# A change to a kernel

A Trainium2 kernel in raw Bass for eight cores. Each change is traced through the code before it is run; then its result is given, and at the end why.

## The reference

~~~python
import jax, jax.numpy as jnp
from jax import lax
import numpy as np
D_MODEL = 1024
BATCH = 8
SEQ = 4096
DEPTH = 1
MLSTM_HEADS = 4
MLSTM_DIM = D_MODEL
MLSTM_HEAD_DIM = MLSTM_DIM // MLSTM_HEADS
MLSTM_CHUNK = 64
CONV_WIDTH = 3
SGU_DIM = D_MODEL
SGU_GROUPS = 8
SGU_GROUP_DIM = SGU_DIM // SGU_GROUPS
SGU_CHUNK = 128
FF_DIM = 4 * D_MODEL
N_BRANCH = 2
N_GATE_ROWS = 4
F_BIAS_LO = 3.0
F_BIAS_HI = 6.0
EPS = 1e-6
IN_SIZES = (2 * MLSTM_DIM, MLSTM_DIM, MLSTM_DIM, SGU_DIM, SGU_DIM, N_BRANCH * D_MODEL, N_GATE_ROWS * MLSTM_HEADS)
D_IN = 2 * MLSTM_DIM + MLSTM_DIM + MLSTM_DIM + SGU_DIM + SGU_DIM + N_BRANCH * D_MODEL + N_GATE_ROWS * MLSTM_HEADS
kernel_name = 'hybrid_mlstm_sgu_block'
def rmsnorm(x, g):
    xf = x.astype(jnp.float32)
    y = xf * lax.rsqrt(jnp.mean(xf * xf, axis=-1, keepdims=True) + EPS)
    return (y * g.astype(jnp.float32)).astype(x.dtype)
def layernorm(x, g, b):
    xf = x.astype(jnp.float32)
    mu = jnp.mean(xf, axis=-1, keepdims=True)
    var = jnp.mean(jnp.square(xf - mu), axis=-1, keepdims=True)
    y = (xf - mu) * lax.rsqrt(var + EPS) * g.astype(jnp.float32) + b.astype(jnp.float32)
    return y.astype(x.dtype)
def modulate(h, shift, scale):
    return h * (1 + scale[:, None, :]) + shift[:, None, :]
def centred_conv(x, w, b):
    pad = CONV_WIDTH // 2
    S = x.shape[1]
    xp = jnp.pad(x, ((0, 0), (pad, pad), (0, 0)))
    y = b
    for j in range(CONV_WIDTH):
        y = y + xp[:, j:j + S, :] * w[j]
    return y
def mlstm_scan(q, k, v, li, lf):
    B, H, S, dk = q.shape
    dv = v.shape[-1]
    L = MLSTM_CHUNK
    NC = S // L
    def chunks(a):
        return jnp.moveaxis(a.reshape((B, H, NC, L) + a.shape[3:]), 2, 0)
    mask = jnp.tril(jnp.ones((L, L), dtype=bool))
    def step(carry, xs):
        C, n, m = carry
        qc, kc, vc, lic, lfc = xs
        b = jnp.cumsum(lfc, axis=-1)
        bL = b[..., -1]
        Dm = b[..., :, None] - b[..., None, :] + lic[..., None, :]
        Dm = jnp.where(mask, Dm, -jnp.inf)
        inter = b + m[..., None]
        m_t = jnp.maximum(inter, jnp.max(Dm, axis=-1))
        w_inter = jnp.exp(inter - m_t)
        P = jnp.exp(Dm - m_t[..., None]) * jnp.einsum('bhtd,bhsd->bhts', qc, kc)
        num = w_inter[..., None] * jnp.einsum('bhtd,bhde->bhte', qc, C) + jnp.einsum('bhts,bhse->bhte', P, vc)
        den = w_inter * jnp.einsum('bhtd,bhd->bht', qc, n) + jnp.sum(P, axis=-1)
        h = num / jnp.maximum(jnp.abs(den), jnp.exp(-m_t))[..., None]
        g = bL[..., None] - b + lic
        m_new = jnp.maximum(bL + m, jnp.max(g, axis=-1))
        wk = jnp.exp(g - m_new[..., None])[..., None] * kc
        decay = jnp.exp(bL + m - m_new)
        C_new = decay[..., None, None] * C + jnp.einsum('bhsd,bhse->bhde', wk, vc)
        n_new = decay[..., None] * n + jnp.sum(wk, axis=-2)
        return (C_new, n_new, m_new), h
    init = (jnp.zeros((B, H, dk, dv), jnp.float32),
            jnp.zeros((B, H, dk), jnp.float32),
            jnp.zeros((B, H), jnp.float32))
    _, hs = lax.scan(step, init, (chunks(q), chunks(k), chunks(v), chunks(li), chunks(lf)))
    return jnp.moveaxis(hs, 0, 2).reshape(B, H, S, dv)
def mlstm_bidirectional(q, k, v, gates):
    fwd = mlstm_scan(q, k, v, gates[0], jax.nn.log_sigmoid(gates[1]))
    flip = lambda a: jnp.flip(a, axis=2)
    bwd = mlstm_scan(flip(q), flip(k), flip(v), flip(gates[2]), flip(jax.nn.log_sigmoid(gates[3])))
    return fwd + flip(bwd)
def spatial_gating(u, v, ln_g, ln_b, w_s, b_s):
    B, S, _ = v.shape
    NC = S // SGU_CHUNK
    vn = layernorm(v, ln_g, ln_b).reshape(B, NC, SGU_CHUNK, SGU_GROUPS, SGU_GROUP_DIM)
    s = jnp.einsum('gpq,bnqgc->bnpgc', w_s, vn) + b_s.T[None, None, :, :, None]
    return u * s.reshape(B, S, SGU_DIM)
def hybrid_layer(x, mod, norm1_g, norm2_g, w_in, b_if, conv_w, conv_b, mh_g,
                 ln_v_g, ln_v_b, w_s, b_s, w_out, w1, w2):
    B, S, _ = x.shape
    H, dh = MLSTM_HEADS, MLSTM_HEAD_DIM
    sh1, sc1, g1, sh2, sc2, g2 = jnp.split(mod, 6, axis=-1)
    h = modulate(rmsnorm(x, norm1_g), sh1, sc1)
    z = h @ w_in
    cuts = []
    acc = 0
    for sz in IN_SIZES[:-1]:
        acc += sz
        cuts.append(acc)
    qk, v_a, o_a, u_b, v_b, mg_pre, if_pre = jnp.split(z, cuts, axis=-1)
    qk = jax.nn.silu(centred_conv(qk, conv_w, conv_b))
    q_a, k_a = jnp.split(qk, 2, axis=-1)
    def heads(a):
        return a.reshape(B, S, H, dh).transpose(0, 2, 1, 3).astype(jnp.float32)
    qh = heads(q_a) * (dh ** -0.5)
    kh = heads(k_a)
    vh = heads(v_a)
    gates = (if_pre.reshape(B, S, N_GATE_ROWS, H) + b_if).transpose(2, 0, 3, 1).astype(jnp.float32)
    hA = mlstm_bidirectional(qh, kh, vh, gates)
    hA = hA * lax.rsqrt(jnp.mean(hA * hA, axis=-1, keepdims=True) + EPS)
    hA = hA.transpose(0, 2, 1, 3).reshape(B, S, MLSTM_DIM) * mh_g.astype(jnp.float32)
    y_a = hA.astype(x.dtype) * jax.nn.sigmoid(o_a)
    y_b = spatial_gating(jax.nn.gelu(u_b, approximate=False), jax.nn.gelu(v_b, approximate=False),
                         ln_v_g, ln_v_b, w_s, b_s)
    gate_a, gate_b = jnp.split(jax.nn.sigmoid(mg_pre), 2, axis=-1)
    mix = gate_a * y_a + gate_b * y_b
    x = x + g1[:, None, :] * (mix @ w_out)
    h2 = modulate(rmsnorm(x, norm2_g), sh2, sc2)
    x = x + g2[:, None, :] * (jnp.square(jax.nn.relu(h2 @ w1)) @ w2)
    return x
def setup_inputs(seed: int = 0) -> dict:
    key = jax.random.key(seed)
    ks = jax.random.split(key, 20)
    D = D_MODEL
    H = MLSTM_HEADS
    nrm = jax.random.normal
    f32 = jnp.float32
    x = nrm(ks[0], (BATCH, SEQ, D), f32)
    c = nrm(ks[1], (BATCH, D), f32)
    w_ada = nrm(ks[2], (DEPTH, D, 6 * D), f32) * (0.5 * D ** -0.5)
    b_ada = 0.01 * nrm(ks[3], (DEPTH, 6 * D), f32)
    norm1_g = 1.0 + 0.01 * nrm(ks[4], (DEPTH, D), f32)
    norm2_g = 1.0 + 0.01 * nrm(ks[5], (DEPTH, D), f32)
    w_in = nrm(ks[6], (DEPTH, D, D_IN), f32) * D ** -0.5
    f_lin = jnp.linspace(F_BIAS_LO, F_BIAS_HI, H, dtype=f32)
    zeros_h = jnp.zeros((H,), f32)
    b_if = jnp.stack([zeros_h, f_lin, zeros_h, f_lin])[None] + 0.1 * nrm(ks[7], (DEPTH, N_GATE_ROWS, H), f32)
    conv_w = nrm(ks[8], (DEPTH, CONV_WIDTH, 2 * MLSTM_DIM), f32) * CONV_WIDTH ** -0.5
    conv_b = 0.01 * nrm(ks[9], (DEPTH, 2 * MLSTM_DIM), f32)
    mh_g = 1.0 + 0.01 * nrm(ks[10], (DEPTH, MLSTM_DIM), f32)
    ln_v_g = 1.0 + 0.01 * nrm(ks[11], (DEPTH, SGU_DIM), f32)
    ln_v_b = 0.01 * nrm(ks[12], (DEPTH, SGU_DIM), f32)
    w_s = nrm(ks[13], (DEPTH, SGU_GROUPS, SGU_CHUNK, SGU_CHUNK), f32) * SGU_CHUNK ** -0.5
    b_s = 1.0 + 0.1 * nrm(ks[14], (DEPTH, SGU_GROUPS, SGU_CHUNK), f32)
    w_out = nrm(ks[15], (DEPTH, D, D), f32) * D ** -0.5
    w1 = nrm(ks[16], (DEPTH, D, FF_DIM), f32) * D ** -0.5
    w2 = nrm(ks[17], (DEPTH, FF_DIM, D), f32) * FF_DIM ** -0.5
    normf_g = 1.0 + 0.01 * nrm(ks[18], (D,), f32)
    return {'x': x, 'c': c, 'w_ada': w_ada, 'b_ada': b_ada, 'norm1_g': norm1_g, 'norm2_g': norm2_g,
            'w_in': w_in, 'b_if': b_if, 'conv_w': conv_w, 'conv_b': conv_b, 'mh_g': mh_g,
            'ln_v_g': ln_v_g, 'ln_v_b': ln_v_b, 'w_s': w_s, 'b_s': b_s, 'w_out': w_out,
            'w1': w1, 'w2': w2, 'normf_g': normf_g}
def reference(x, c, w_ada, b_ada, norm1_g, norm2_g, w_in, b_if, conv_w, conv_b, mh_g,
              ln_v_g, ln_v_b, w_s, b_s, w_out, w1, w2, normf_g):
    c_act = jax.nn.silu(c)
    for l in range(DEPTH):
        mod = c_act @ w_ada[l] + b_ada[l]
        x = hybrid_layer(x, mod, norm1_g[l], norm2_g[l], w_in[l], b_if[l], conv_w[l], conv_b[l],
                         mh_g[l], ln_v_g[l], ln_v_b[l], w_s[l], b_s[l], w_out[l], w1[l], w2[l])
    return rmsnorm(x, normf_g)
~~~

## The kernel

This version passes the check below. Parts that the changes do not touch are left out, as marked.

~~~python
import numpy as np
import ml_dtypes
from contextlib import ExitStack
import concourse.bass as bass
import concourse.mybir as mybir
from concourse.bass_utils import run_bass_kernel_spmd
F32 = mybir.dt.float32
BF16 = mybir.dt.bfloat16
ALU = mybir.AluOpType
AF = mybir.ActivationFunctionType
D = 1024
S = 4096
NT = 32
DIN = 8208
# ... lines 15 to 29 left out
class Op:
    __slots__ = ("eng", "fn", "deps", "gid", "seg", "signal", "dsem", "dval", "count", "occ", "lat",
                 "pos", "fin", "nrem", "succ", "rdy", "waits", "is_bar", "line", "soft", "_excl", "rank")
SYNC_LAT = 0.35
class Sched:
# ... lines 35 to 40 left out
        self.consts = []
    def R(self, *key):
        r = self.res.get(key)
        if r is None:
            r = Res(key)
            self.res[key] = r
        return r
    def op(self, eng, fn, reads=(), writes=(), dsem=None, occ=0.3, lat=None):
# ... lines 49 to 55 left out
        o.dsem = dsem
        o.dval = 0
        o.count = 0
        o.occ = occ
        o.lat = occ if lat is None else lat
# ... lines 61 to 69 left out
        def add(d, is_soft=False):
# ... lines 71 to 74 left out
        if excl:
            reads = [r for r in reads if r.name[0] != "bank"]
        if any(r.name[0] == "consts" for r in reads):
            reads = list(reads) + self.consts
# ... lines 79 to 91 left out
        writes = list(writes) + excl
        if dsem is not None:
            add(dsem.last, is_soft=True)
            dsem.n += 1
            o.dval = 16 * dsem.n
            dsem.last = o
# ... lines 98 to 108 left out
    def alias(self, old, new):
        prev = []
        for key in old:
            r = self.R(*key)
            prev += ([r.lw] if r.lw is not None else []) + r.rd
        prev = list({o.gid: o for o in prev}.values())
        for key in new:
            r = self.R(*key)
            assert r.lw is None and not r.rd, key
            r.rd = list(prev)
    def barrier(self):
        self.seg += 1
    def schedule(self):
# ... lines 122 to 127 left out
        for si, ops in enumerate(segs):
# ... lines 129 to 132 left out
            for o in ops:
                for d in o.deps:
                    d.succ.append(o)
            urgent = si in self.by_rank
            ready = {e: [] for e in ENGS}
            pend = {e: [] for e in ENGS}
            for o in ops:
                if o.nrem == 0:
                    heapq.heappush(pend[o.eng], (0.0, o.gid, o))
# ... lines 142 to 147 stand in the diff
                    if ready[e]:
                        st = free[e]
                    elif pend[e]:
                        st = max(pend[e][0][0], free[e])
                    else:
                        continue
                    if best is None or st < best[0]:
                        best = (st, e)
                st, e = best
                while pend[e] and pend[e][0][0] <= st + 1e-9:
                    rt, gid, o = heapq.heappop(pend[e])
                    heapq.heappush(ready[e], ((o.rank, gid, o) if urgent else (rt, gid, o)))
# ... lines 160 to 165 stand in the diff
                    lat = 0.0 if (sc.eng == o.eng and o.dsem is None) else SYNC_LAT
                    sc.rdy = max(sc.rdy, o.fin + lat)
                    sc.nrem -= 1
                    if sc.nrem == 0:
                        heapq.heappush(pend[sc.eng], (sc.rdy, sc.gid, sc))
            last_dma = {}
            for o in ops:
                if o.dsem is not None:
                    last_dma[o.dsem] = o
            bar = Op()
            bar.eng = "sp"; bar.fn = None; bar.gid = -1; bar.seg = si; bar.signal = False
            bar.dsem = None; bar.dval = 0; bar.count = 0; bar.is_bar = True
            bar.deps = [seg_order[e][-1] for e in ENGS if e != "sp" and seg_order[e]] + list(last_dma.values())
            seg_order["sp"].append(bar)
            if si + 1 < nseg:
                for e in ENGS:
                    if e != "sp":
                        b2 = Op()
                        b2.eng = e; b2.fn = None; b2.gid = -1; b2.seg = si; b2.signal = False
                        b2.dsem = None; b2.dval = 0; b2.count = 0; b2.is_bar = True
# ... lines 186 to 192 left out
        for e in ENGS:
            seen = {}
            for o in order[e]:
                need = {}
                for d in o.deps:
                    if d.gid in getattr(o, "soft", ()):
                        continue
                    if d.dsem is not None:
                        key, val = d.dsem, d.dval
# ... lines 202 to 210 left out
                for key, (val, d) in need.items():
                    seen[key] = val
                    if d.dsem is None:
                        d.signal = True
                    o.waits.append(d)
        for e in ENGS:
            c = 0
            for o in order[e]:
                if o.signal and o.dsem is None:
# ... lines 220 to 222 left out
def build_program(debug=False, stop_after=99):
    nc = bass.Bass("TRN2", target_bir_lowering=False)
    SCH = Sched()
    R = SCH.R
    def din(name, shape, dt=F32):
        return nc.dram_tensor(name, list(shape), dt, kind="ExternalInput").ap()
    x = din("x", [S, D])
    c_b = din("c_b", [128, 8])
    w_ada = din("w_ada", [D, 6 * D])
    b_ada = din("b_ada", [1, 6 * D])
    n1gb = din("n1gb", [128, D])
    n2gp = din("n2gp", [128, 8])
    w_in = din("w_in", [D, DIN])
    bifb = din("bifb", [128, 512])
    cwp = din("cwp", [128, 48])
    cbp = din("cbp", [128, 16])
    mhgb = din("mhgb", [128, D])
    lngb = din("lngb", [128, D])
    lnbb = din("lnbb", [128, D])
    wsT = din("wsT", [128, 1024])
    bsp = din("bsp", [128, 8])
# ... lines 244 to 247 left out
    cmask = din("cmask", [128, 640])
    identb = din("identb", [128, 128], BF16)
    out = nc.dram_tensor("out", [S, D], F32, kind="ExternalOutput").ap()
    sk = "ExternalOutput" if debug else "Internal"
    mod_d = nc.dram_tensor("mod_d", [6 * D], F32, kind=sk).ap()
    mix_d = nc.dram_tensor("mix_d", [S, D], BF16, kind=sk).ap()
    hf_d = [nc.dram_tensor(f"hf{j}_d", [S, 256], F32, kind=sk).ap() for j in range(2)]
    wq_d = [nc.dram_tensor(f"wq{j}_d", [128, 8, 768], BF16, kind=sk).ap() for j in range(4)]
    wg_d = [nc.dram_tensor(f"wg{j}_d", [128, 8, 512], BF16, kind=sk).ap() for j in range(4)]
# ... lines 257 to 261 left out
    with es:
        arena = es.enter_context(nc.sbuf_tensor("arena", [128, ARENA_WORDS], F32))
        ps_all = es.enter_context(nc.psum_tensor("ps", [128, 4096], F32))[:, :]
        banks = [ps_all[:, i * 512:(i + 1) * 512] for i in range(8)]
        esem = {e: es.enter_context(nc.semaphore(f"sem_{e}")) for e in ENGS}
        nsem = [0]
        def new_dsem():
            nsem[0] += 1
            return DSem(es.enter_context(nc.semaphore(f"dsem{nsem[0]}")))
        ptr = [0]
        def alloc(shape, dt=F32):
            n = 1
            for s_ in shape[1:]:
                n *= s_
            nb = n * (4 if dt == F32 else 2)
            nb = (nb + 31) // 32 * 32
            off = ptr[0]
            ptr[0] += nb
            assert (ptr[0] <= top[0] or off >= top[0]) and ptr[0] <= ARENA_WORDS * 4, ("arena overflow", ptr[0], top[0])
            ap = arena[:, off // 4:(off + nb) // 4]
            if dt != F32:
                ap = ap.bitcast(dt)
            ap = ap[:, 0:n]
            if len(shape) == 3:
                ap = ap.rearrange("p (a b) -> p a b", a=shape[1], b=shape[2])
            return ap
# ... lines 288 to 299 left out
        def bank_bf(i):
            return banks[i][:, :].bitcast(BF16)
        def PB(i):
            return R("bank", i)
# ... lines 304 to 307 left out
            return n
        def E(eng, fn, reads=(), writes=(), occ=0.3):
            return SCH.op(eng, fn, reads, writes, occ=occ)
        def DMA(q, o_ap, i_ap, reads, writes, sem, **kw):
            if q == "pool":
# ... lines 313 to 319 stand in the diff
                for (o_, l_, r_, st, sp) in items:
                    ins = e.matmul(o_, l_, r_, start=st, stop=sp)
                return ins
            t = 0.0
            for (o_, l_, r_, st, sp) in items:
                t += max(64, nfree(r_)) * 0.000417 * (4 if l_.dtype == F32 else 1) + 0.0025
            t /= share
            return SCH.op("pe", fn, reads, writes, occ=t, lat=t + 0.15)
# ... lines 328 to 335 left out
        def ACTF(o_, i_, func, reads, writes, eng="act", **kw):
            t = 0.17 + nfree(o_) * 0.000833 + (0.19 if "accum_out" in kw else 0.0)
            t += 0.093 * sum(not isinstance(kw.get(n_, 1.0), float) for n_ in ("scale", "bias"))
            return SCH.op("act", lambda e, o_=o_, i_=i_, func=func, kw=kw: e.activation(o_, i_, func, **kw),
                          reads, writes, occ=t)
# ... lines 341 to 349 left out
        def TT(eng, o_, a_, b_, op, reads, writes):
            return E(eng, lambda e, o_=o_, a_=a_, b_=b_, op=op: e.tensor_tensor(o_, a_, b_, op), reads, writes,
                     0.6 if op == ALU.pow else vcost(eng, o_))
        def STT(o_, a_, sc, b_, op0, op1, reads, writes):
            return E("dve", lambda e, o_=o_, a_=a_, sc=sc, b_=b_, op0=op0, op1=op1:
                     e.scalar_tensor_tensor(o_, a_, sc, b_, op0, op1), reads, writes, vcost("dve", o_))
        def RSTD(ve_ap, out_ap, r_in, r_out):
            return TT("pool", out_ap, ve_ap, neghalf[:, 0:1], ALU.pow, [r_in, RC], [r_out])
        RC = R("consts")
        ident = alloc([128, 128], BF16)
        neghalf = alloc([128, 8])
        n2gs = alloc([128, 8])
        base_ffn = ptr[0]
        cm = alloc([128, 640])
        maskF = cm[:, 0:128]
        maskB = cm[:, 128:256]
        ones = cm[:, 256:384]
        maskFq = cm[:, 384:512]
        maskBq = cm[:, 512:640]
        cB = alloc([128, 8])
        bifs = alloc([128, 512])
# ... lines 371 to 387 stand in the diff
        lgs = alloc([128, D])
        lbs = alloc([128, D])
        A1b = alloc([128, D])
        B1b = alloc([128, D])
        NXB = 3
        xb = [alloc([128, D]) for _ in range(NXB)]
        xsem = [new_dsem() for _ in range(NXB)]
        xh = [alloc([128, D], BF16) for _ in range(2)]
        ss = alloc([128, 64])
        st2 = alloc([128, 4 * 16])
        wg = alloc([128, 8, 16], BF16)
        cact = alloc([128, 8])
        bh = alloc([128, 8])
# ... lines 401 to 451 stand in the diff
            TS("dve", ss[:, 32 + i:33 + i], ss[:, i:i + 1], 1.0 / D, EPS, ALU.mult, ALU.add, [R("ss", i)], [R("ve", i)])
            RSTD(ss[:, 32 + i:33 + i], ss[:, i:i + 1], R("ve", i), R("rs", i))
        def norm1_b(i):
            k3, k2 = i % NXB, i % 2
            e = "dve" if i == 0 else "pool"
            ACTF(xb[k3], xb[k3], AF.Copy, [R("xb", k3), R("rs", i)], [R("xb", k3)], scale=ss[:, i:i + 1])
            TT(e, xb[k3], xb[k3], A1b, ALU.mult, [R("xb", k3), R("A1b")], [R("xb", k3)])
            TT(e, xh[k2], xb[k3], B1b, ALU.add, [R("xb", k3), R("B1b")], [R("xh", k2)])
        def norm1_t(i):
# ... lines 461 to 509 stand in the diff
                 for kc in range(8) for j in range(4)], [R("cact"), R("wst")], [PB(6)], share=3)
# ... lines 511 to 528 stand in the diff
        for i in range(NT):
            k = i % 2
            sb = (i % 4) * 16
            if i + 2 < NT:
# ... lines 533 to 539 stand in the diff
                cs = slice(hh * 512, (hh + 1) * 512)
                ACTF(gv[k][:, cs], banks[2 + hh][:, :], AF.Gelu, [PB(2 + hh)], [R("gv", k, hh)])
                E("dve", lambda e, o_=st2[:, sb + hh * 6:sb + hh * 6 + 6], i_=gv[k][:, cs]: e.bn_stats(o_, i_),
                  [R("gv", k, hh)], [R("st2", i % 4, hh)], 0.7)
            for hh in range(2):
                cs = slice(hh * 512, (hh + 1) * 512)
                ACTF(gu[k][:, cs], banks[hh][:, :], AF.Gelu, [PB(hh)], [R("gu", k, hh)])
# ... lines 547 to 566 left out
            for rnd in range(2):
                MMG([(banks[6][:, (g8 % 4) * 128:(g8 % 4 + 1) * 128], wss[:, g8, :], vn[k][:, g8 * 128:(g8 + 1) * 128],
                      True, True) for g8 in range(4 * rnd, 4 * rnd + 4)], [R("vn", k), R("wss")], [PB(6)])
                for g8 in range(4 * rnd, 4 * rnd + 4):
                    gs = slice(g8 * 128, (g8 + 1) * 128)
                    STT(gu[k][:, gs], banks[6][:, (g8 % 4) * 128:(g8 % 4 + 1) * 128], bh[:, g8:g8 + 1], gu[k][:, gs],
# ... lines 573 to 580 stand in the diff
        if stop_after <= 2:
            return finish(nc, SCH, esem, None)
        gsc = {nm: alloc([128, 128]) for nm in ["uF", "sF", "uB", "sB"]}
        wvi = alloc([128, 256])
        base_heads = ptr[0]
# ... lines 586 to 589 left out
        for (SPx, c0, key) in [(SPf, 4, "SPf"), (SPb, 12, "SPb")]:
# ... lines 591 to 609 left out
        SCH.barrier()
        if stop_after <= 2.2:
            return finish(nc, SCH, esem, None)
        SCH.by_rank.add(SCH.seg)
        ptr[0] = base_heads
# ... lines 615 to 621 left out
        wqkv = alloc([128, 8, 768], BF16)
        wqkv_sem = new_dsem()
        wog = alloc([128, 8, 512], BF16)
        wog_sem = new_dsem()
# ... lines 626 to 629 left out
        hfo_sem = [new_dsem() for _ in range(2)]
        hfi = [alloc([128, 256]) for _ in range(3)]
        hfi_sem = [new_dsem() for _ in range(3)]
# ... lines 633 to 636 left out
        mxo_sem = [new_dsem() for _ in range(2)]
        mhs = [alloc([128, 256]) for _ in range(2)]
        mhs_sem = [new_dsem() for _ in range(2)]
# ... lines 640 to 645 left out
        def load_qkv(h):
            DMA("sp", wqkv, wq_d[h], [R("wq_d", h, j) for j in range(3)], [R("wqkv")], wqkv_sem)
        def load_og(h):
            DMA("sp", wog, wg_d[h], [R("wg_d", h, j) for j in range(2)], [R("wog")], wog_sem)
            DMA("sp", mhs[h % 2], mhgb[:, h * 256:(h + 1) * 256], [], [R("mhs", h % 2)], mhs_sem[h % 2])
        free_slots = list(range(NS))
        slot_of = {}
        BQ = [0, 1]
        BV, BOG, BN, BD = 2, 3, {"F": 4, "B": 5}, 6
        qctr = [0]
        def conv_w(h, ct):
            return (0 if ct < 2 else 8) + h * 2 + (ct % 2)
# ... lines 658 to 664 stand in the diff
                cti = conv_w(h, ct)
                TS("dve", halo[:, ct, 1:8, 0], zz[:, ct, :, 0], cws[:, cti * 3:cti * 3 + 1], None, ALU.mult, None,
                   [PB(BV), RC], [R("halo", ct)])
                TS("dve", halo[:, ct, 0:7, 1], zz[:, ct, :, 1], cws[:, cti * 3 + 2:cti * 3 + 3], None, ALU.mult, None,
                   [PB(BV), RC], [R("halo", ct)])
        def prep_qk(h, b, ct):
            sl = slot_of[(h, b)]
            bk = BQ[qctr[0] % 2]
            a = qctr[0] % 3
            qctr[0] += 1
            cti = conv_w(h, ct)
# ... lines 676 to 682 stand in the diff
            STT(ac[:, 0:511], z[:, 1:512], cws[:, cti * 3 + 2:cti * 3 + 3], ac[:, 0:511], ALU.mult, ALU.add, [PB(bk), RA, RC], [RA])
            TT("dve", ac[:, 0:512:511], ac[:, 0:512:511], halo[:, ct, b, :], ALU.add, [RA, R("halo", ct)], [RA])
            if ct < 2:
                ACTF(qS[sl][:, ct, :], ac, AF.Silu, [RA, RC], [R("q", sl, ct)], bias=cbs[:, cti:cti + 1])
            else:
                ACTF(kTb[b % 2][:, ct - 2, :], ac, AF.Silu, [RA, RC], [R("kT", b % 2, ct - 2)], bias=cbs[:, cti:cti + 1])
        def prep_v(h, b, pr):
# ... lines 690 to 696 stand in the diff
            uF2 = gsc["uF"][:, i0 * 4 + h:i0 * 4 + h + 5:4]
            TT("dve", vS["F"][b % 2][:, 2 * pr:2 * pr + 2, 0:256], v3, uF2.unsqueeze(2).to_broadcast([128, 2, 256]), ALU.mult,
               [PB(BV), RGS], [R("v", "F", b % 2, pr)])
            for j in range(2):
                c_ = (i0 + j) * 4 + h
                ACTF(vS["B"][sl][:, 2 * pr + j, 0:256], banks[BV][:, j * 256:(j + 1) * 256], AF.Copy, [PB(BV), RGS],
                     [R("v", "B", sl, pr)], scale=gsc["uB"][:, c_:c_ + 1])
        def prep_s(h, b):
            sl = slot_of[(h, b)]
            c0 = 4 * b * 4 + h
# ... lines 707 to 775 left out
        def chunk_pair(hF, iF, hB, iB):
# ... lines 777 to 781 left out
            if hF is not None:
                recur("F", hF, iF)
            if hB is not None:
                bsl = slice(iB * 128, (iB + 1) * 128)
# ... lines 786 to 792 stand in the diff
                TS("dve" if hF is None else "pool", tg[k2], tg[k2], 0.5, 0.5, ALU.mult, ALU.add, [RT], [RT])
                TT("pool", y2[k2], tg[k2][:, 0:256], tg[k2][:, 256:512], ALU.mult, [RT], [R("y2", k2)])
                TT("pool", y2[k2], y2[k2], mhs[hB % 2], ALU.mult, [R("y2", k2), R("mhs", hB % 2)], [R("y2", k2)])
            aF = None if hF is None else iF * 4 + hF
            aB = None if hB is None else 128 + iB * 4 + hB
            if aF is None:
# ... lines 799 to 813 left out
            if hF is not None:
                fsl = slice(iF * 128, (iF + 1) * 128)
                ACTF(hfo[k2], banks[BN["F"]][:, 0:256], AF.Copy, [PB(BN["F"]), RSM], [R("hfo", k2)], scale=sml[:, so + 2:so + 3])
                DMA("sp", hf_d[hF % 2][fsl, :], hfo[k2], [R("hfo", k2)], [RHF(hF, iF)], hfo_sem[k2])
            if hB is not None:
                STT(hs[k2], banks[BN["B"]][:, 0:256], sml[:, so + 3:so + 4], hfi[k3], ALU.mult, ALU.add,
                    [PB(BN["B"]), RSM, R("hfi", k3)], [R("hs", k2)])
                RS2 = R("sq", t % NSM)
                ACTF(junk3, hs[k2], AF.Square, [R("hs", k2)], [R("junk3"), RS2], accum_out=sml[:, so + 4:so + 5])
                TS("pool", sml[:, so + 5:so + 6], sml[:, so + 4:so + 5], 1.0 / 256.0, EPS, ALU.mult, ALU.add, [RS2], [RS2])
                RSTD(sml[:, so + 5:so + 6], sml[:, so + 6:so + 7], RS2, RS2)
# ... lines 825 to 837 stand in the diff
            if 1 < hF:
                load_og(hF - 1)
            for k in range(8):
                nxt = hF * 8 + k + 1
                for m in range(4):
                    i = 4 * k + m
                    chunk_pair(hF if hF < 4 else None, i, hF - 1 if hF > 0 else None, NT - 1 - i)
                    if nxt < len(blocks):
# ... lines 846 to 854 stand in the diff
            return finish(nc, SCH, esem, None)
        SCH.by_rank.add(SCH.seg)
        ptr[0] = base_ffn
        top[0] = ARENA_WORDS * 4
        w1s = alloc([128, 64, 512], BF16).rearrange("p (c k) n -> p c k n", c=8)
        w2s = alloc([128, 32, D], BF16)
        wos = alloc([128, 16, 512], BF16).rearrange("p (c k) n -> p c k n", c=2)
        g1s = alloc([128, D])
        g2s = alloc([128, D])
        nfs = alloc([128, D])
        A2p = alloc([128, 8])
        B2p = alloc([128, 8])
        sm4 = alloc([128, 256])
        xg = [alloc([128, 2, D]) for _ in range(2)]
        xg_sem = [[new_dsem() for _ in range(2)] for _ in range(2)]
        mxi = [alloc([128, D], BF16) for _ in range(2)]
        mxi_sem = [new_dsem() for _ in range(2)]
        mai = alloc([128, D], BF16)
        mai_sem = new_dsem()
# ... lines 874 to 879 left out
        ob_sem = [new_dsem() for _ in range(2)]
        gsem = [new_dsem() for _ in range(5)]
        w1sem = [new_dsem() for _ in range(8)]
        w2sem = [new_dsem() for _ in range(8)]
        wosem = [new_dsem() for _ in range(2)]
        NG = S // 256
        out_ops = []
        def load_group(g):
            kg = g % 2
            for s_ in range(2):
                i = 2 * g + s_
                ts_ = slice(i * 128, (i + 1) * 128)
                DMA("sp", mxi[s_], mix_d[ts_, :], [RM(i)], [R("mxi", s_)], mxi_sem[s_])
                DMA("sp", mai, mixa_d[ts_, :], [R("mixa_d", i, hh_) for hh_ in range(4)], [R("mai")], mai_sem)
                DMA("sp", xg[kg][:, s_, :], x[ts_, :], [], [R("xg", kg, s_)], xg_sem[kg][s_])
# ... lines 895 to 918 left out
        def h2_ev(g, s_, kcs):
            kg = g % 2
            for kc in kcs:
                o_, i_ = h2T[kg][:, kc, s_ * 128:(s_ + 1) * 128], bank_bf(2)[:, kc * 128:(kc + 1) * 128]
# ... lines 923 to 949 left out
        def final(g):
            kg = g % 2
            for s_ in range(2):
# ... lines 953 to 960 left out
                ACTF(tf[s_], xg[kg][:, s_, :], AF.Square, [RX], rt + [R("s5", so)], accum_out=sm4[:, so + 3:so + 4])
                TS("dve", sm4[:, so + 4:so + 5], sm4[:, so + 3:so + 4], 1.0 / D, EPS, ALU.mult, ALU.add, [R("s5", so)], [R("v5", so)])
                RSTD(sm4[:, so + 4:so + 5], sm4[:, so + 5:so + 6], R("v5", so), R("r5", so))
                STT(tf[s_], xg[kg][:, s_, :], sm4[:, so + 5:so + 6], nfs, ALU.mult, ALU.mult,
                    [RX, R("r5", so), R("nfs")], rt)
                out_ops.append(DMA("sp", out[ts_, :], tf[s_], rt, [R("out", i)], ob_sem[s_]))
# ... lines 967 to 982 stand in the diff
                  10: [lambda: mix_out(g, 0, 0)], 11: [lambda: mix_out(g, 0, 1)],
                  12: [lambda: resid(g, 0), lambda: mix_out(g, 1, 0)], 13: [lambda: mix_out(g, 1, 1)],
                  17: [lambda: h2_tr(g, 0), lambda: resid(g, 1)], 23: [lambda: h2_tr(g, 1)]}
            for s_ in range(2):
                for kc in range(0, 8, 2):
                    st.setdefault(17 + 6 * s_ + kc // 2, []).append(lambda s_=s_, kc=kc: h2_ev(g, s_, [kc, kc + 1]))
# ... lines 989 to 1017 left out
        return finish(nc, SCH, esem, out_ops)
def finish(nc, SCH, esem, out_ops):
    order = SCH.schedule()
    def replay(e, h):
        for o in order[e]:
            for d in o.waits:
                if d.dsem is not None:
                    h.wait_ge(d.dsem.handle, d.dval)
# ... lines 1026 to 1032 left out
            if o.dsem is not None:
                ins.then_inc(o.dsem.handle, 16)
# ... lines 1035 to 1053 left out
def host_inputs(b, x, c, w_ada, b_ada, norm1_g, norm2_g, w_in, b_if, conv_w, conv_b, mh_g,
# ... lines 1055 to 1061 left out
    cm = np.concatenate([mF, mB, np.ones((128, 128), f), mF / 16.0, mB / 16.0], axis=1)
    cw = np.asarray(conv_w[0], f)
    cwp = np.ascontiguousarray(cw.reshape(3, 16, 128).transpose(2, 1, 0).reshape(128, 48))
    cbp = np.ascontiguousarray(np.asarray(conv_b[0], f).reshape(16, 128).T)
# ... lines 1066 to 1094 left out
~~~

## The check

Each version is built for the chip and then run in the instruction-level simulator with its race detector on. The run must end, and the outputs must be finite and agree with the reference within bounds. A version can fail by a data race, a semaphore race, a deadlock, NaN or inf, wrong values, a read of memory that it has not written, or a refusal by the build. The simulator fills memory that was never written with NaN and refuses most reads of bytes that still belong to an earlier tile. The race detector takes semaphore waits and drains, with what follows from them, as order. Queue order serves between TensorE's matmuls and transposes, except in the row-tile case below; on another engine it does not order a compute instruction's write after an earlier compute instruction's read, whatever the distance. It also counts as data races, when nothing orders them, two engines on one PSUM bank and 32-partition quadrant, reads included; two matmuls from different row tiles of one tiling mode into one bank and quadrant; and two Pool instructions in which different Q7 cores both read or both write the same 16 partitions, the cores being counted from each operand's start partition. A wait on an engine's compute instruction covers its earlier compute instructions. Most reads of SBUF or PSUM bytes last written under another tensor's name are refused, padding included.

## Change 1, to the kernel above

~~~diff
--- before.py
+++ after.py
@@ -142,6 +142,7 @@
             free = {e: 0.0 for e in ENGS}
             seg_order = {e: [] for e in ENGS}
             left = len(ops)
+            qfree = {"sp": 0.0, "pool": 0.0}
             while left:
                 best = None
                 for e in ENGS:
@@ -160,6 +161,9 @@
                 o = heapq.heappop(ready[e])[2]
                 free[e] = st + o.occ
                 o.fin = st + o.lat
+                if o.dsem is not None:
+                    qfree[e] = max(qfree[e], st + 1.0) + o.lat - 3.0
+                    o.fin = max(o.fin, qfree[e] + 2.0)
                 seg_order[e].append(o)
                 left -= 1
                 for sc in o.succ:
@@ -313,7 +317,7 @@
                 sem = new_dsem()
             nbytes = nfree(o_ap) * o_ap.shape[0] * (4 if o_ap.dtype == F32 else 2)
             return SCH.op(q, lambda e, o_ap=o_ap, i_ap=i_ap, kw=kw: e.dma_start(out=o_ap, in_=i_ap, **kw),
-                          reads, writes, dsem=sem, occ=0.4 if q == "sp" else 1.5, lat=3.0 + nbytes / (200e3 if q == 'sp' else 120e3))
+                          reads, writes, dsem=sem, occ=0.4 if q == "sp" else 1.5, lat=3.0 + nbytes / (280e3 if q == 'sp' else 100e3))
         def MMG(items, reads, writes, share=1):
             def fn(e, items=items):
                 ins = None
@@ -371,17 +375,21 @@
         cws = alloc([128, 48])
         cbs = alloc([128, 16])
         bss = alloc([128, 8])
-        for n, (dst, src) in enumerate([(ident, identb), (cm, cmask), (cB, c_b), (bifs, bifb), (cws, cwp), (cbs, cbp),
-                           (bss, bsp), (n2gs, n2gp)]):
-            SCH.consts.append(R("const", n))
-            DMA("sp", dst, src, [], [R("const", n)], new_dsem())
+        consts = [(cB, c_b), (cm, cmask), (ident, identb), (bifs, bifb), (bss, bsp), (cws, cwp), (cbs, cbp), (n2gs, n2gp)]
+        SCH.consts = [R("const", n) for n in range(len(consts))]
+        def load_const(n):
+            DMA("sp", consts[n][0], consts[n][1], [], [R("const", n)], new_dsem())
         E("pool", lambda e: e.memset(neghalf, -0.5), [], [RC])
-        hT = alloc([128, 8, S], BF16)
+        hT = alloc([128, 8 * S], BF16)
+        hT4 = hT.rearrange("p (b k n) -> p b k n", b=8, k=8)
+        def hTt(kc, i):
+            return hT4[:, i // 4, kc, (i % 4) * 128:(i % 4 + 1) * 128]
         base_persist = ptr[0]
         def RH(i):
             return R("hT", i)
         SCH.by_rank.add(SCH.seg)
-        RMOD = R("mod_d")
+        def RMOD(n):
+            return [R("mod_d", n + m, j) for m in range(2) for j in range(4)]
         G = alloc_top([128, 32, 16])
         wsgu = [alloc([128, 8, 512], BF16) for _ in range(6)]
         wss = alloc([128, 8, 128], BF16)
@@ -401,51 +409,63 @@
         bada = alloc([128, 512])
         row = alloc([128, 512])
         wst = alloc([128, 8, 512])
-        base_mod = ptr[0]
-        bsem = new_dsem()
-        msem = new_dsem()
         wasem = [new_dsem() for _ in range(8)]
-        wst2 = wst.rearrange("p a b -> p (a b)")
-        wad = [wsgu[4 + j].bitcast(F32).rearrange("p a b -> p (a b)") for j in range(2)]
-        wad += [wst2[:, 0:2048], wst2[:, 2048:4096]] + [alloc([128, 2048]) for _ in range(4)]
+        hst = [hT[:, j * 8192:(j + 1) * 8192].bitcast(F32) for j in range(1, 4)] + [wst.rearrange("p a b -> p (a b)")]
+        wad = [hst[j // 2][:, (j % 2) * 2048:(j % 2 + 1) * 2048] for j in range(8)]
         n1s = lgs
-        for j in range(4):
-            DMA("sp", bada[32 * j:32 * j + 1, :], b_ada[0:1, j * 512:(j + 1) * 512], [], [R("bada")], new_dsem())
-        ACTF(cact, cB, AF.Silu, [RC], [R("cact")])
+        DMA("pool", wss, wsT.rearrange("p (g q) -> p g q", g=8), [], [R("wss")], None)
+        DMA("pool", wg, w_in[:, 8192:8208].rearrange("(kc p) n -> p kc n", p=128), [], [R("wg")], None)
         def load_x(i):
             DMA("sp", xb[i % NXB], x[i * 128:(i + 1) * 128, :], [], [R("xb", i % NXB)], xsem[i % NXB])
+        load_const(0)
         for kc in range(8):
             DMA("sp", wad[kc], w_ada[kc * 128:(kc + 1) * 128, 0:2048], [], [R("wad", kc)], wasem[kc])
-            if kc == 1:
-                load_x(0)
-                DMA("sp", n1s, n1gb, [], [R("lgs")], msem)
-        load_x(1)
-        def p2_weight_loads():
-            for n, g in enumerate((2, 3, 0, 1, 4, 5)):
-                c0 = 4096 + g * 512 if g < 4 else 7168 + (g - 4) * 512
-                DMA("pool", wsgu[g], w_in[:, c0:c0 + 512].rearrange("(kc p) n -> p kc n", p=128),
-                    [R("wad", 4)] if n == 0 else [], [R("wsgu", g)], None)
-                if n == 2:
-                    DMA("pool", wss, wsT.rearrange("p (g q) -> p g q", g=8), [], [R("wss")], None)
-                    DMA("pool", wg, w_in[:, 8192:8208].rearrange("(kc p) n -> p kc n", p=128), [], [R("wg")], None)
+        load_const(1)
+        for j in range(4):
+            DMA("sp", bada[32 * j:32 * j + 1, :], b_ada[0:1, j * 512:(j + 1) * 512], [], [R("bada", j)], new_dsem())
+        load_x(0)
+        DMA("sp", n1s, n1gb, [], [R("lgs")], new_dsem())
+        load_const(2)
+        ACTF(cact, cB, AF.Silu, [R("const", 0)], [R("cact")])
         for kc in range(8):
             MMG([(banks[0][32 * j:32 * j + 1, 0:512], cact[:, kc:kc + 1], wad[kc][:, j * 512:(j + 1) * 512], kc == 0, kc == 7)
                  for j in range(4)], [R("cact"), R("wad", kc)], [PB(0)], share=3)
-            if kc == 4:
-                for j in range(2):
-                    SCH.alias([("wad", j)], [("wsgu", 4 + j)])
-                p2_weight_loads()
-        lnsem = new_dsem()
+        for j in range(4):
+            SCH.alias([("wad", 2 * j), ("wad", 2 * j + 1)], [("stg", j)])
+        stg_sem = [new_dsem() for _ in range(4)]
+        def load_wsgu(n):
+            g = (2, 3, 0, 1, 4, 5)[n]
+            b = n % 4
+            c0 = 4096 + g * 512 if g < 4 else 7168 + (g - 4) * 512
+            DMA("sp", hst[b].rearrange("p (k n) -> p k n", k=8), w_in[:, c0:c0 + 512].rearrange("(kc p) n -> p kc n", p=128),
+                [], [R("stg", b)], stg_sem[b])
+        for n in range(4):
+            load_wsgu(n)
+            if n == 0:
+                load_x(1)
+            if n == 2:
+                load_x(2)
+                for m in range(3, 8):
+                    load_const(m)
         for j in range(4):
             pr = slice(32 * j, 32 * j + 1)
-            TT("dve", row[pr, :], banks[0][pr, :], bada[pr, :], ALU.add, [PB(0), R("bada")], [R("row", j)])
-            MMG([(banks[1 + j][:, 0:512], ones[pr, 0:128], row[pr, :], True, True)], [R("row", j), RC], [PB(1 + j)])
+            TT("dve", row[pr, :], banks[0][pr, :], bada[pr, :], ALU.add, [PB(0), R("bada", j)], [R("row", j)])
+            MMG([(banks[1 + j][:, 0:512], ones[pr, 0:128], row[pr, :], True, True)], [R("row", j), R("const", 1)], [PB(1 + j)])
         for j in range(2):
             cs = slice(j * 512, (j + 1) * 512)
             ACTF(B1b[:, cs], banks[1 + j][:, :], AF.Copy, [PB(1 + j)], [R("B1b")])
             STT(A1b[:, cs], banks[3 + j][:, :], 1.0, n1s[:, cs], ALU.add, ALU.mult, [PB(3 + j), R("lgs")], [R("A1b")])
-        DMA("sp", lgs, lngb, [R("B1b"), R("A1b")], [R("lgs")], lnsem)
+        DMA("sp", lgs, lngb, [R("B1b"), R("A1b")], [R("lgs")], new_dsem())
         DMA("sp", lbs, lnbb, [], [R("lbs")], new_dsem())
+        def cast_group(n):
+            g = (2, 3, 0, 1, 4, 5)[n]
+            b = n % 4
+            for q in range(4):
+                o_, i_ = wsgu[g].rearrange("p k n -> p (k n)")[:, q * 1024:(q + 1) * 1024], hst[b][:, q * 1024:(q + 1) * 1024]
+                if q % 2:
+                    ACTF(o_, i_, AF.Copy, [R("stg", b)], [R("wsgu", g, q)])
+                else:
+                    E("dve", lambda e, o_=o_, i_=i_: e.tensor_copy(o_, i_), [R("stg", b)], [R("wsgu", g, q)], 0.75)
         def norm1_a(i):
             k3 = i % NXB
             ACTF(xh[i % 2], xb[k3], AF.Square, [R("xb", k3)], [R("xh", i % 2), R("ss", i)], accum_out=ss[:, i:i + 1])
@@ -461,49 +481,44 @@
             k2 = i % 2
             TRG([(bank_bf(7)[:, kc * 128:(kc + 1) * 128], xh[k2][:, kc * 128:(kc + 1) * 128]) for kc in range(8)],
                 [R("xh", k2), RC], [PB(7)])
-            ACTF(hT[:, :, i * 128:(i + 1) * 128], bank_bf(7).rearrange("p (a b) -> p a b", a=8, b=128), AF.Copy,
+            ACTF(hT4[:, i // 4, :, (i % 4) * 128:(i % 4 + 1) * 128], bank_bf(7).rearrange("p (a b) -> p a b", a=8, b=128), AF.Copy,
                  [PB(7)], [RH(i)])
         norm1_a(0)
-        load_x(2)
         norm1_a(1)
         norm1_b(0)
         norm1_t(0)
-        norm1_b(1)
-        norm1_t(1)
-        norm1_a(2)
-        load_x(3)
-        SCH.alias([("wad", kc) for kc in range(2, 8)],
-                  [("sg", k, hh) for k in range(2) for hh in range(2)] + [("gu", k, hh) for k in range(2) for hh in range(2)]
-                  + [("gv", k, hh) for k in range(2) for hh in range(2)] + [("vn", k) for k in range(2)]
-                  + [("mxb",), ("wst",)])
-        ptr[0] = base_mod
+        for n in range(6):
+            cast_group(n)
+            if n < 2:
+                load_wsgu(n + 4)
+            if n == 0:
+                norm1_b(1)
+                norm1_t(1)
+                norm1_a(2)
+                load_x(3)
+        SCH.alias([("stg", 0), ("stg", 1), ("stg", 2)], [("hT", i) for i in range(8, 32)])
+        SCH.alias([("stg", 3)], [("wst",)])
         gu = [alloc([128, D]) for _ in range(2)]
         gv = [alloc([128, D]) for _ in range(2)]
         sg = [alloc([128, D]) for _ in range(2)]
         vn = [alloc([128, D], BF16) for _ in range(2)]
-        mxb = [alloc([128, D], BF16)] * 2
-        mxb_sem = [new_dsem()] * 2
+        mxb_sem = [new_dsem() for _ in range(2)]
         TS("dve", wss, wss, 0.5, None, ALU.mult, None, [R("wss")], [R("wss")])
         TS("dve", bh, bss, 0.5, None, ALU.mult, None, [RC], [R("bh")])
-        precast = []
-        for h in range(4):
-            for j, c0 in enumerate((0, 1024, 2048)):
-                precast.append((wq_d[h][:, :, j * 256:(j + 1) * 256], c0 + h * 256, R("wq_d", h, j)))
-        for h in range(4):
-            for j, c0 in enumerate((3072, 6144)):
-                precast.append((wg_d[h][:, :, j * 256:(j + 1) * 256], c0 + h * 256, R("wg_d", h, j)))
-        def cast_weights(i):
-            if 8 <= i < 8 + len(precast):
-                dst, c0, rr = precast[i - 8]
-                DMA("pool", dst, w_in[:, c0:c0 + 256].rearrange("(kc p) n -> p kc n", p=128), [R("ss", i)], [rr], None)
+        def cast_piece(kind, h, j, after):
+            if kind == "q":
+                dst, c0, rr = wq_d[h][:, :, j * 256:(j + 1) * 256], (0, 1024, 2048)[j] + h * 256, R("wq_d", h, j)
+            else:
+                dst, c0, rr = wg_d[h][:, :, j * 256:(j + 1) * 256], (3072, 6144)[j] + h * 256, R("wg_d", h, j)
+            DMA("pool", dst, w_in[:, c0:c0 + 256].rearrange("(kc p) n -> p kc n", p=128), after, [rr], None)
         wst_sem = new_dsem()
-        b2sem = new_dsem()
-        rowsem = new_dsem()
+        b2sem = [new_dsem() for _ in range(4)]
+        rowsem = [new_dsem() for _ in range(4)]
         def mod_load(n):
             c0 = 2048 + n * 512
             DMA("sp", wst, w_ada[:, c0:c0 + 512].rearrange("(kc p) n -> p kc n", p=128), [R("ss", 3 + 3 * n)], [R("wst")], wst_sem)
             for j in range(4):
-                DMA("sp", bada[32 * j:32 * j + 1, 0:128], b_ada[0:1, c0 + j * 128:c0 + (j + 1) * 128], [], [R("bada")], b2sem)
+                DMA("sp", bada[32 * j:32 * j + 1, 0:128], b_ada[0:1, c0 + j * 128:c0 + (j + 1) * 128], [], [R("bada", j)], b2sem[j])
         def mod_part(n):
             c0 = 2048 + n * 512
             MMG([(banks[6][32 * j:32 * j + 1, 0:128], cact[:, kc:kc + 1], wst[:, kc, j * 128:(j + 1) * 128], kc == 0, kc == 7)
@@ -511,18 +526,18 @@
             for j in range(4):
                 pr = slice(32 * j, 32 * j + 1)
                 TT("dve", row[pr, 0:128], banks[6][pr, 0:128], bada[pr, 0:128], ALU.add,
-                   [PB(6), R("bada")], [R("row", j)])
+                   [PB(6), R("bada", j)], [R("row", j)])
                 DMA("sp", mod_d[c0 + j * 128:c0 + (j + 1) * 128].rearrange("(o n) -> o n", o=1), row[pr, 0:128],
-                    [R("row", j)], [RMOD], rowsem)
+                    [R("row", j)], [R("mod_d", n, j)], rowsem[j])
         def RM(i):
             return R("mix_d", i)
         RG = R("gates")
         def p2_proj(i):
             for g in (2, 3, 0, 1, 4, 5):
-                MMG([(banks[g][:, 0:512], hT[:, kc, i * 128:(i + 1) * 128], wsgu[g][:, kc, :],
-                      kc == 0, kc == 7) for kc in range(8)], [RH(i), R("wsgu", g)], [PB(g)])
+                MMG([(banks[g][:, 0:512], hTt(kc, i), wsgu[g][:, kc, :],
+                      kc == 0, kc == 7) for kc in range(8)], [RH(i)] + [R("wsgu", g, q) for q in range(4)], [PB(g)])
         def p2_gates(i):
-            MMG([(banks[6][:, 0:16], hT[:, kc, i * 128:(i + 1) * 128], wg[:, kc, :], kc == 0, kc == 7)
+            MMG([(banks[6][:, 0:16], hTt(kc, i), wg[:, kc, :], kc == 0, kc == 7)
                  for kc in range(8)], [RH(i), R("wg")], [PB(6)])
             TT("dve", G[:, i, :], banks[6][:, 0:16], bifs[:, i * 16:(i + 1) * 16], ALU.add, [PB(6), RC], [RG])
         p2_proj(0)
@@ -533,7 +548,8 @@
                 norm1_b(i + 2)
             if i + 3 < NT:
                 norm1_a(i + 3)
-                cast_weights(i + 3)
+                if 20 <= i < 23:
+                    cast_piece("q", 0, i - 20, [R("ss", i)])
             if i + 4 < NT:
                 load_x(i + 4)
             for hh in range(2):
@@ -573,8 +589,8 @@
                         ALU.add, ALU.mult, [PB(6), R("bh"), R("gu", k, g8 // 4)], [R("gu", k, g8 // 4)])
             ryb = [R("gu", k, 0), R("gu", k, 1)]
             rsg = [R("sg", k, 0), R("sg", k, 1)]
-            STT(mxb[k], sg[k], 1.0, gu[k], ALU.add, ALU.mult, ryb + rsg, [R("mxb")])
-            DMA("sp", mix_d[i * 128:(i + 1) * 128, :], mxb[k], [R("mxb")], [RM(i)], mxb_sem[k])
+            STT(vn[k], sg[k], 1.0, gu[k], ALU.add, ALU.mult, ryb + rsg, [R("vn", k)])
+            DMA("sp", mix_d[i * 128:(i + 1) * 128, :], vn[k], [R("vn", k)], [RM(i)], mxb_sem[k])
         SCH.barrier()
         ptr[0] = base_persist
         top[0] = ARENA_WORDS * 4
@@ -658,7 +674,7 @@
         def halo_part(h):
             for ct in range(4):
                 MMG([(banks[BV][:, ct * 14:(ct + 1) * 14].rearrange("p (b n) -> p b n", b=7), wqkv[:, kc, ct * 128:(ct + 1) * 128],
-                      hT[:, kc, 511:4095].rearrange("p (b n) -> p b n", n=512)[:, :, 0:2], kc == 0, kc == 7)
+                      hT[:, 511 + kc * 512:511 + kc * 512 + 28672].rearrange("p (b n) -> p b n", n=4096)[:, :, 0:3586:3585], kc == 0, kc == 7)
                      for kc in range(8)], [RH(i) for i in range(NT)] + [R("wqkv")], [PB(BV)])
             zz = banks[BV][:, 0:56].rearrange("p (c b n) -> p c b n", c=4, b=7)
             for ct in range(4):
@@ -676,7 +692,7 @@
             ac = acc[a]
             RA = R("acc", a)
             z = banks[bk]
-            MMG([(z[:, 0:512], wqkv[:, kc, ct * 128:(ct + 1) * 128], hT[:, kc, b * 512:(b + 1) * 512], kc == 0, kc == 7)
+            MMG([(z[:, 0:512], wqkv[:, kc, ct * 128:(ct + 1) * 128], hT4[:, b, kc, :], kc == 0, kc == 7)
                  for kc in range(8)], [RH(4 * b + j) for j in range(4)] + [R("wqkv")], [PB(bk)])
             ACTF(ac, z[:, 0:512], AF.Copy, [PB(bk), RC], [RA], scale=cws[:, cti * 3 + 1:cti * 3 + 2])
             STT(ac[:, 1:512], z[:, 0:511], cws[:, cti * 3:cti * 3 + 1], ac[:, 1:512], ALU.mult, ALU.add, [PB(bk), RA, RC], [RA])
@@ -690,7 +706,7 @@
             sl = slot_of[(h, b)]
             for j in range(2):
                 i = 4 * b + 2 * pr + j
-                MMG([(banks[BV][:, j * 256:(j + 1) * 256], hT[:, kc, i * 128:(i + 1) * 128], wqkv[:, kc, 512:768],
+                MMG([(banks[BV][:, j * 256:(j + 1) * 256], hTt(kc, i), wqkv[:, kc, 512:768],
                       kc == 0, kc == 7) for kc in range(8)], [RH(i), R("wqkv")], [PB(BV)])
             i0 = 4 * b + 2 * pr
             v3 = banks[BV].rearrange("p (a b) -> p a b", a=2)
@@ -786,7 +802,7 @@
                 k3 = t % 3
                 DMA("sp", hfi[k3], hf_d[hB % 2][bsl, :], [RHF(hB, iB)], [R("hfi", k3)], hfi_sem[k3])
                 recur("B", hB, iB)
-                MMG([(banks[BOG][:, 0:512], hT[:, kc, bsl], wog[:, kc, :], kc == 0, kc == 7) for kc in range(8)],
+                MMG([(banks[BOG][:, 0:512], hTt(kc, iB), wog[:, kc, :], kc == 0, kc == 7) for kc in range(8)],
                     [RH(iB), R("wog")], [PB(BOG)])
                 RT = R("tg", k2)
                 ACTF(tg[k2], banks[BOG][:, 0:512], AF.Tanh, [PB(BOG)], [RT], scale=0.5)
@@ -825,13 +841,14 @@
                 STT(mxo[k2], hs[k2], sml[:, so + 6:so + 7], y2[k2], ALU.mult, ALU.mult,
                     [R("hs", k2), RS2, R("y2", k2)], [R("mxo", k2)])
                 DMA("sp", mixa_d[bsl, hB * 256:(hB + 1) * 256], mxo[k2], [R("mxo", k2)], [R("mixa_d", iB, hB)], mxo_sem[k2])
+        pieces = [("g", 0, 0), ("g", 0, 1), ("q", 1, 0), ("q", 1, 1), ("q", 1, 2), ("q", 2, 0), ("q", 2, 1), ("q", 2, 2),
+                  ("g", 1, 0), ("g", 1, 1), ("q", 3, 0), ("q", 3, 1), ("q", 3, 2), ("g", 2, 0), ("g", 2, 1), ("g", 3, 0), ("g", 3, 1)]
         casts = [(wo_d[j], w_out[:, j * 512:(j + 1) * 512].rearrange("(kc p) n -> p kc n", p=128), R("wo_d", j))
                  for j in range(2)]
         for j in range(8):
             casts.append((w1_d[j], w1[:, j * 512:(j + 1) * 512].rearrange("(kc p) n -> p kc n", p=128), R("w1_d", j)))
             casts.append((w2_d[j], w2[j * 512:(j + 1) * 512, :].rearrange("(f p) n -> p f n", p=128), R("w2_d", j)))
         blocks = [(h, b) for h in range(4) for b in range(8)]
-        load_og(0)
         for m in range(4):
             prep_part(0, 0, m)
         for hF in range(5):
@@ -846,9 +863,14 @@
                         prep_part(blocks[nxt][0], blocks[nxt][1], m)
                 if hF > 0:
                     free_slots.append(slot_of[(hF - 1, 7 - k)])
-                if nxt >= 6 and nxt < 6 + len(casts):
-                    dst, src, rr = casts[nxt - 6]
-                    DMA("pool", dst, src, [R("P", "F", (nxt % 8) % 2)], [rr], None)
+                pace = [R("P", "F", (nxt % 8) % 2)]
+                for kind, h_, j_ in pieces[2 * nxt - 2:2 * nxt]:
+                    cast_piece(kind, h_, j_, pace)
+                if nxt == 5:
+                    load_og(0)
+                if nxt >= 10 and nxt < 10 + len(casts):
+                    dst, src, rr = casts[nxt - 10]
+                    DMA("pool", dst, src, pace, [rr], None)
         SCH.barrier()
         ptr[0] = 0
         if stop_after <= 3:
@@ -967,16 +989,16 @@
         load_group(0)
         DMA("sp", wos[:, 0], wo_d[0], [R("wo_d", 0)], [R("wos", 0)], wosem[0])
         DMA("sp", wos[:, 1], wo_d[1], [R("wo_d", 1)], [R("wos", 1)], wosem[1])
-        DMA("sp", g1s, mod_d[2048:3072].partition_broadcast(128), [RMOD], [R("g1s")], gsem[0])
-        DMA("sp", A2p, mod_d[4096:5120].rearrange("(c p) -> p c", p=128), [RMOD], [R("A2p")], gsem[1],
+        DMA("sp", g1s, mod_d[2048:3072].partition_broadcast(128), RMOD(0), [R("g1s")], gsem[0])
+        DMA("sp", A2p, mod_d[4096:5120].rearrange("(c p) -> p c", p=128), RMOD(4), [R("A2p")], gsem[1],
             allow_slow_non_contiguous=True)
-        DMA("sp", B2p, mod_d[3072:4096].rearrange("(c p) -> p c", p=128), [RMOD], [R("B2p")], gsem[2],
+        DMA("sp", B2p, mod_d[3072:4096].rearrange("(c p) -> p c", p=128), RMOD(2), [R("B2p")], gsem[2],
             allow_slow_non_contiguous=True)
         STT(A2p, A2p, 1.0, n2gs, ALU.add, ALU.mult, [R("A2p"), RC], [R("A2p")])
         for c in range(8):
             DMA("sp", w1s[:, c], w1_d[c], [R("w1_d", c)], [R("w1s", c)], w1sem[c])
             DMA("sp", w2s[:, 4 * c:4 * c + 4, :], w2_d[c], [R("w2_d", c)], [R("w2s", c)], w2sem[c])
-        DMA("sp", g2s, mod_d[5120:6144].partition_broadcast(128), [RMOD], [R("g2s")], gsem[3])
+        DMA("sp", g2s, mod_d[5120:6144].partition_broadcast(128), RMOD(6), [R("g2s")], gsem[3])
         DMA("sp", nfs, nfgb, [], [R("nfs")], gsem[4])
         def p4_steps(g):
             st = {1: [lambda: load_group(g)], 6: [lambda: mix_tr(g, 0)], 8: [lambda: mix_tr(g, 1)],
~~~

### Trace

1. Inventory, in diff order.
 - `schedule`: adds `qfree` and changes `o.fin` for DMAs. DMA `lat` constants change.
 - Constants: list reordered, DMAs deferred through `load_const`.
 - `hT`: becomes flat `[128, 8*S]` with view `hT4` (b, k, n). `RMOD` becomes a function.
 - Start of phase 2: `wad` moves into `hT` and `wst`. `wsgu` is loaded as fp32 into `hst[b]` under `R("stg", b)`, then cast to `R("wsgu", g, q)`.
 - `bada`, `b2sem` and `rowsem` are split by j. `mxb` is dropped for `vn[k]`, with two `mxb_sem`.
 - Casts of `wq_d`/`wg_d`: three pieces in phase 2, 17 in the heads phase. `load_og(0)` moves to `nxt == 5`, and `casts` starts at 10.
 - Users of `hT` (`halo_part`, `prep_qk`, `prep_v`, `BOG` matmul, gates) take new indices. Phase 4 reads `RMOD(n)`.

2. Scheduler. Can the model alter correctness? `qfree[e]` has keys "sp" and "pool". Every printed `DMA` uses one of those two. `o.fin` only feeds `sc.rdy`, and an op enters `pend` only when `nrem` is 0. The order remains a topological order of the dependency graph, soft edges included. Each engine's stream may differ, but waits are derived from `o.deps` afterwards. No cycle can come from this.

3. Constants. Does any op read one before its DMA has been recorded? `load_const` runs 0, then 1, then 2, then 3..7 inside `if n == 2`: all eight. Before the last of them come `ACTF(cact, cB, ...)`, reading `R("const", 0)`, and the `wad` matmuls, reading `cact`. The `ones` matmul reads `R("const", 1)`, and `ones` is in `cm`, entry 1. The first RC readers are in `norm1_a(0)` (RSTD), after all eight. `neghalf` is memset under RC as a write. Closed by the call order.

4. `hT` geometry. 8 blocks × 8 kc × 512 = 32768 = 8*S. `hTt(kc, i)` for i = 0 gives block 0, columns 0..127; i = 17 gives block 4, 128..255; i = 31 gives block 7, 384..511. The writer in `norm1_t` uses the same block and columns for all k, an `[128, 8, 128]` pattern matching the bank view. `prep_qk` reads `hT4[:, b, kc, :]`, tiles 4b..4b+3, matching its RH list.

5. Halo. The old positions are 511+512b and 512(b+1) for b = 0..6. In the new layout these are b*4096 + kc*512 + 511 and (b+1)*4096 + kc*512, a difference of 3585. The slice starts at 511 + kc*512 with 28672 = 7*4096 elements, and `0:3586:3585` gives indices 0 and 3585. For kc = 7 the slice ends at 4095 + 28672 = 32767, inside 32768. The pattern [4096, 7], [3585, 2] matches the output's b=7, n=2 and lies wholly in the free dimension. Values unchanged.

6. `hst` placement. `hT[:, j*8192:(j+1)*8192].bitcast(F32)` for j = 1..3 has 4096 fp32 words each, even element offsets, so 4-byte alignment holds. These are blocks 2..7, tiles 8..31. `hst[3]` is `wst`, 4096 words. `wad[7]` is `hst[3][:, 2048:4096]`. Do early writes of tiles 0 and 1 collide? They lie in block 0, elements 0..4095, below 8192.

7. Hand-over of those bytes.
 - wad to stg: `SCH.alias([("wad", 2*j), ("wad", 2*j+1)], [("stg", j)])` puts the DMAs and the matmuls into `stg`'s readers, so `load_wsgu(0)` waits for both matmuls of slot 0.
 - Loads 4 and 5 are emitted after `cast_group(0)` and `cast_group(1)`, whose readers they wait for. `stg_sem[0]` reaches 16, then 32, and the second increment cannot start before a cast has waited for the first.
 - stg to hT: the second alias comes after all six casts. `stg` 0 holds load 4 and its four casts, `stg` 1 load 5, `stg` 2 load 2. `hT` 8..31 have no earlier op, so the assertion holds. `norm1_t(8)` depends on casts on both ACT and DVE.
 - `stg` 3 goes to `wst`, first used by `mod_load`. Closed.

8. Cast contents. g comes from (2, 3, 0, 1, 4, 5)[n] in both load and cast, b = n % 4. Source order (k n) equals `wsgu`'s flattened (k n). Four quarters of 1024 cover 4096. ACT Copy and DVE `tensor_copy`, SBUF fp32 to SBUF bf16, are legal. The fp32 DMA on SP casts nothing, as the Trainium skill's DMA page demands of the hardware path. `p2_proj` reads all four q of every g.

9. Small semaphores. `b2sem[j]`: mod_load(n+1) writes `bada` j after the TT of n has read it, so the first increment is complete. `rowsem[j]`: the next TT into `row` j waits for the earlier DMA's read, and the next DMA follows that TT. `mxb_sem[k]`: tile i+2's writing of `vn[k]` waits for DMA i. `xsem`: load_x(2) is slot 2's first use; load_x(3) comes after `norm1_b(0)` in code order. `n1s` and `lngb` share `R("lgs")` and have their own semaphores.

10. `vn[k]` reused as output. Is it overwritten while the matmuls read it? Both `rnd` groups read `R("vn", k)` and are emitted before the STT that writes `R("vn", k)`. The layernorm lines writing `vn` are left out; the old alias list names the resource `("vn", k)`. bf16 into `mix_d` bf16 is as before.

11. Space. The old peak from `base_mod` was four fp32 [128, 2048], 32 KiB. The new one is gu, gv, sg at 8 KiB each plus vn 4 KiB, 28 KiB from the same point. `hT` keeps its 64 KiB. Semaphores: pool DMAs fall from 46 to 40, the others rise by ten, net four more. The printed ones total about 130, well below the 256 the Trainium skill's overview gives.

12. DRAM pieces. Does any load precede its producer in code order? Then no dependency of the load on its producer would exist. `pieces[2*nxt-2:2*nxt]`: nxt 1 gives g0; 2 gives q1 parts 0, 1; 3 gives q1 part 2, q2 part 0; 4 the rest of q2; 5 gives g1; 6 and 7 q3 and g2 part 0; 8 g2 part 1 and g3 part 0; 9 g3 part 1. 3 + 17 = 20, all. `load_og(0)` at nxt 5 follows g0; `load_og(1)` at hF = 2 (nxt 17) follows g1. `load_qkv(1)`'s call is left out, but it serves block 8, prepared at nxt = 8, and the single `wqkv` is still needed for blocks before it; q1 is in by nxt 3. q0 is cast at i = 20, 21, 22, before the barrier. `casts` has 18 entries at nxt 10..27, and nxt reaches 40.

13. `pace` only adds readers on `R("P", "F", ·)`. Later preps may wait for a DMA, which is slower but acyclic, since edges point to earlier ops.

14. `RMOD`. `mod_d` offset is 2048 + 512n: g1 is n 0, 1; B2p at 3072 n 2, 3; A2p at 4096 n 4, 5; g2 at 5120 n 6, 7. These match `RMOD(0)`, (2), (4), (6), and a barrier lies between anyway.

15. Weighing. No fault was met. The riskiest new access is the fp32 staging inside `hT` tiles 8..31, which is closed by `SCH.alias([("stg", 0), ("stg", 1), ("stg", 2)], [("hT", i) for i in range(8, 32)])`. Some risk remains in left-out lines that might name `hT`, `mxb` or `RMOD` in the old form. The forecast is a pass.

Verdict before the run: it passes the check (chance of passing: 87 in 100).

### Result

The version passed the check.

## Why change 1 passed

A near version gave wrong values:

~~~text
output 0 (8, 4096, 1024): relative error 1.743e-01 (under 2e-2 is asked for); farthest at (3, 3735, 465): 2.203718662261963 for -0.6471913456916809
~~~

From that version to this one:

~~~diff
--- before.py
+++ after.py
@@ -143,4 +143,5 @@
             seg_order = {e: [] for e in ENGS}
             left = len(ops)
+            qfree = {"sp": 0.0, "pool": 0.0}
             while left:
                 best = None
@@ -161,4 +162,7 @@
                 free[e] = st + o.occ
                 o.fin = st + o.lat
+                if o.dsem is not None:
+                    qfree[e] = max(qfree[e], st + 1.0) + o.lat - 3.0
+                    o.fin = max(o.fin, qfree[e] + 2.0)
                 seg_order[e].append(o)
                 left -= 1
@@ -314,5 +318,5 @@
             nbytes = nfree(o_ap) * o_ap.shape[0] * (4 if o_ap.dtype == F32 else 2)
             return SCH.op(q, lambda e, o_ap=o_ap, i_ap=i_ap, kw=kw: e.dma_start(out=o_ap, in_=i_ap, **kw),
-                          reads, writes, dsem=sem, occ=0.4 if q == "sp" else 1.5, lat=3.0 + nbytes / (200e3 if q == 'sp' else 120e3))
+                          reads, writes, dsem=sem, occ=0.4 if q == "sp" else 1.5, lat=3.0 + nbytes / (280e3 if q == 'sp' else 100e3))
         def MMG(items, reads, writes, share=1):
             def fn(e, items=items):
@@ -430,9 +434,12 @@
             SCH.alias([("wad", 2 * j), ("wad", 2 * j + 1)], [("stg", j)])
         stg_sem = [new_dsem() for _ in range(4)]
-        for n, g in enumerate((2, 3, 0, 1, 4, 5)):
+        def load_wsgu(n):
+            g = (2, 3, 0, 1, 4, 5)[n]
             b = n % 4
             c0 = 4096 + g * 512 if g < 4 else 7168 + (g - 4) * 512
             DMA("sp", hst[b].rearrange("p (k n) -> p k n", k=8), w_in[:, c0:c0 + 512].rearrange("(kc p) n -> p kc n", p=128),
                 [], [R("stg", b)], stg_sem[b])
+        for n in range(4):
+            load_wsgu(n)
             if n == 0:
                 load_x(1)
@@ -483,4 +490,6 @@
         for n in range(6):
             cast_group(n)
+            if n < 2:
+                load_wsgu(n + 4)
             if n == 0:
                 norm1_b(1)
~~~

The change is easiest to break where four staging buffers serve six weight groups. Dependencies follow the order in which ops are recorded, so each reload must be recorded after the casts that read the old contents. The passing version does this: `cast_group(n)`, then `if n < 2:` and `load_wsgu(n + 4)`. With `b = n % 4`, load 4 writes `stg` 0 after the four casts of group n = 0 have become its readers, and load 5 follows the casts of n = 1.

The near version ran all six loads in `for n, g in enumerate((2, 3, 0, 1, 4, 5))` before any cast. Load 4 replaced load 0 in `hst[0]`, and load 5 replaced load 1 in `hst[1]`. The casts for `wsgu[2]` and `wsgu[3]` then read the columns meant for `wsgu[4]` and `wsgu[5]`. Banks 2 and 3 feed `gv`, so the spatial gating branch used wrong but finite projections, in properly ordered accesses. That fits relative error 1.743e-01 with no race reported.

The differing `qfree` and `lat` lines feed only the scheduler's time estimates. The rule about recorded order comes from the code; the message gives only wrong values and names no buffer.

On a chip. No chip run of this version is shown, and a pass in the simulator leaves that open.

The trace in hindsight. The forecast was right. Step 7 decided it: it placed `load_wsgu(4)` and `load_wsgu(5)` after `cast_group(0)` and `cast_group(1)`, exactly what the near version lacked. Step 8 matched group, buffer and columns, and step 2 rightly cleared the timing estimates. Recounted: halo step 3585 with last slice end 32767, 28 KiB against the old 32 KiB, pool DMAs 46 to 40 with ten other semaphores added, 20 pieces, 18 `casts` at `nxt` 10..27.

Steps 9, 10 and 12 rested partly on left-out lines: the calls of `mod_load`, the writer of `vn`, the call of `load_qkv(1)`. The pass settles these for the simulator, along with the doubt in step 15 about old names for `hT`, `mxb` or `RMOD`.

To carry over. When a change stages more loads than it has buffers in a builder that derives dependencies from recorded order, check by hand that each reload of a buffer is recorded after every reader of its earlier contents; the wrong order can be free of races and still give wrong values.
